# A change to a kernel

A Trainium2 kernel in raw Bass. Each change is traced through the code before it is run; then its result is given, and at the end why.

## The inputs

From the reference program:

~~~python
D_MODEL = 1024
BATCH = 1
SEQ = 1024
DEPTH = 1
MIX_WIDTH = D_MODEL
ATTN_WIDTH = MIX_WIDTH // 2
RET_WIDTH = MIX_WIDTH - ATTN_WIDTH
HEAD_DIM = 64
N_Q_HEADS = ATTN_WIDTH // HEAD_DIM
N_KV_HEADS = 2
GQA_GROUP = N_Q_HEADS // N_KV_HEADS
WINDOW = 128
BLOCK = 128
RET_HEADS = 4
RET_DK = RET_WIDTH // RET_HEADS
RET_DV = RET_WIDTH // RET_HEADS
CHUNK = 128
D_FF = 4 * D_MODEL
EPS = 1e-6
NEG_INF = -1e30
IN_SPLITS = (ATTN_WIDTH, N_KV_HEADS * HEAD_DIM, N_KV_HEADS * HEAD_DIM, RET_HEADS * RET_DK, RET_HEADS * RET_DK, RET_HEADS * RET_DV, RET_WIDTH)
IN_WIDTH = ATTN_WIDTH + 2 * N_KV_HEADS * HEAD_DIM + 2 * RET_HEADS * RET_DK + RET_HEADS * RET_DV + RET_WIDTH
kernel_name = 'hybrid_swa_sink_retention_adaln_block'
_drawn_inputs = setup_inputs
def setup_inputs(seed: int = 0) -> dict:
    key = jax.random.key(seed)
    ks = jax.random.split(key, 14)
    f32 = jnp.float32
    def normal(k, shape, scale):
        return jax.random.normal(k, shape, f32) * scale
    return {
        'x': normal(ks[0], (BATCH, SEQ, D_MODEL), 1.0),
        'c': normal(ks[1], (BATCH, D_MODEL), 1.0),
        'norm1_g': 1.0 + normal(ks[2], (DEPTH, D_MODEL), 0.05),
        'norm2_g': 1.0 + normal(ks[3], (DEPTH, D_MODEL), 0.05),
        'w_ada': normal(ks[4], (DEPTH, D_MODEL, 6 * D_MODEL), 0.5 * D_MODEL ** -0.5),
        'b_ada': normal(ks[5], (DEPTH, 6 * D_MODEL), 0.02),
        'w_in': normal(ks[6], (DEPTH, D_MODEL, IN_WIDTH), D_MODEL ** -0.5),
        'q_norm_g': 1.0 + normal(ks[7], (DEPTH, HEAD_DIM), 0.05),
        'k_norm_g': 1.0 + normal(ks[8], (DEPTH, HEAD_DIM), 0.05),
        'sinks': normal(ks[9], (DEPTH, N_Q_HEADS), 0.5),
        'ret_norm_g': 1.0 + normal(ks[10], (DEPTH, RET_WIDTH), 0.05),
        'w_out': normal(ks[11], (DEPTH, MIX_WIDTH, D_MODEL), MIX_WIDTH ** -0.5),
        'w_mlp1': normal(ks[12], (DEPTH, D_MODEL, D_FF), D_MODEL ** -0.5),
        'w_mlp2': normal(ks[13], (DEPTH, D_FF, D_MODEL), D_FF ** -0.5),
    }
def setup_inputs(seed=0):
    import zlib
    import numpy as np
    out = dict(_drawn_inputs(seed))
    spreads = {}
    factors = {'norm1_g': 3.787,
     'q_norm_g': 8.0,
     'k_norm_g': 8.0,
     'sinks': 200.0,
     'ret_norm_g': 7.364,
     'norm2_g': 8.0}
    for name, (base, spread) in spreads.items():
        noise = np.random.default_rng([zlib.crc32(name.encode()), seed]).standard_normal(out[name].shape)
        drawn = base * np.exp(spread * noise) if base else spread * noise
        out[name] = __import__('jax').numpy.asarray(drawn.astype(out[name].dtype))
    for name, factor in factors.items():
        out[name] = (out[name] * factor).astype(out[name].dtype)
    return out
~~~

## The kernel

This version passes the check below. Parts that the changes do not touch are left out, as marked.

~~~python
from contextlib import ExitStack
import concourse.bass as bass
from concourse import mybir
F32 = mybir.dt.float32
F32R = mybir.dt.float32r
ALU = mybir.AluOpType
ACT = mybir.ActivationFunctionType
AX_X = mybir.AxisListType.X
P = 128
D = 1024
S = 1024
KT = D // P
NB = S // P
HALF = 512
# ... lines 15 to 25 left out
HK = KT // 2
PAIRS = 16
CHUNK_PAIRS = 4
CHUNKS = PAIRS // CHUNK_PAIRS
# ... lines 30 to 34 left out
B11, B21, T2, T1, T3, B22, NT4 = range(7)
A11, A12, S2, S1, S3, S4, A22 = range(7)
# ... lines 37 to 40 left out
for _p in range(PAIRS):
    if AHEAD <= _p + 1 < PAIRS:
        SEQUENCE += [(_p + 1, A11), (_p + 1, A12)]
    SEQUENCE += [(_p, _i) for _i in up_order(_p)]
SEQUENCE += [(_w, _i) for _w in range(PAIRS, 2 * PAIRS) for _i in range(7)]
PRODUCT = {_wi: _n + 1 for _n, _wi in enumerate(SEQUENCE)}
SPLITS = [(0, A11), (0, A12), (0, S1), (0, S2), (0, S4), (0, S3), (0, A22)]
SPLITS += [(_w, _i) for _w in range(1, AHEAD) for _i in (A11, A12)]
for _w in range(2 * PAIRS):
    _a = _w + 2 if _w < PAIRS else _w + 1
# ... lines 51 to 75 stand in the diff
C_W = 1552
V_C, V_BADA, V_N1, V_N2, V_RET, V_QG, V_KG, V_ROWS = 0, 8, 56, 64, 72, 76, 77, 78
def shape_constants():
    import numpy as np
    c = np.zeros((P, C_W), np.float64)
# ... lines 81 to 94 left out
def hybrid_layer(nc, x, c, norm1_g, norm2_g, w_ada, b_ada, w_in, q_norm_g, k_norm_g, sinks,
                 ret_norm_g, w_out, w_mlp1, w_mlp2, consts, x_spill, out):
    ctx = ExitStack()
    with ctx:
        KB = 1024
        BASE = 16512
        ACTS, REG, WTS, TMPB, TMP = BASE, BASE + 64 * KB, BASE + 160 * KB, BASE + 184 * KB, BASE + 200 * KB
        def at(name, shape, off, dt=F32):
            return nc.alloc_sbuf_tensor_at(name, [P] + shape, dt, offset=off)
# ... lines 104 to 106 left out
        x1t = at("x1t", [KT, S], REG)
        CMB = {B11: (ACTS, ACTS + 8 * KB), B22: (ACTS + 16 * KB, ACTS + 24 * KB), B21: (ACTS + 32 * KB, ACTS + 40 * KB),
               T3: (ACTS + 48 * KB, ACTS + 56 * KB), T1: (REG + 32 * KB, REG + 40 * KB), T2: (REG + 48 * KB, REG + 64 * KB),
               NT4: (REG + 56 * KB, REG + 72 * KB)}
        cmb_hi = [at(f"cmb_hi{i}", [HK, HALF], CMB[i][0], F32R) for i in range(7)]
        cmb_lo = [at(f"cmb_lo{i}", [HK, HALF], CMB[i][1], F32R) for i in range(7)]
        cmb_f = [at(f"cmb_f{i}", [HK, HALF], CMB[i][1]) for i in range(7)]
        wm_hi = at("wm_hi", [7 * HK, P], REG + 80 * KB, F32R)
        wm_lo = at("wm_lo", [7 * HK, P], WTS + 8 * KB, F32R)
        wm_f = at("wm_f", [7 * HK, P], WTS + 8 * KB)
        RAW = [[[WTS + (4 * o + 2 * l) * KB for l in range(2)] for o in range(2)],
# ... lines 118 to 127 stand in the diff
        cst = at("cst", [C_W], TMP)
        small = {}
        o = TMP + C_W * 4
        for name, *shape in (("vec", V_ROWS), ("ct", KT), ("ada", 6 * KT), ("a1", KT), ("a2", KT), ("qg8", 1), ("eps", 1),
                             ("ss", NB), ("sd8", NB), ("rs8", NB), ("sink", NQ), ("nsink", NQ),
# ... lines 133 to 196 left out
        def sem(name):
            return ctx.enter_context(nc.semaphore(name))
# ... lines 199 to 235 left out
        s_ones = sem("ones_set")
        s_diag2, s_rinv2 = sem("x1_diag_ready"), sem("x1_rms_inverse_spread")
        s_h2, s_f2, s_act2 = sem("normed2"), sem("normed2_shifted"), sem("normed2_split")
        s_tf, s_th, s_tl = sem("normed2_sums"), sem("normed2_sums_hi"), sem("normed2_sums_split")
        s_rawm = [sem("mlp_raw_loaded_0"), sem("mlp_raw_loaded_1")]
# ... lines 241 to 250 stand in the diff
        out_t = out[0].rearrange("(b p) n -> p b n", p=P)
        block = ctx.enter_context(nc.Block())
        def wait(eng, s, v):
            if not isinstance(v, int) or v > 0:
                eng.wait_ge(s, v)
        def wait_used(eng, t):
            if t >= T_A:
                eng.wait_ge(s_mma, 3 if t == T_A else 2 * min(t - T_A + 1, N_OUT))
            elif t >= 0:
                eng.wait_ge(s_mmp, t + 1)
        def n_loads(t):
            return 2 if TQ <= t < TQ + GQA or T_A <= t < T_B else 1
        def loaded(t):
# ... lines 264 to 271 stand in the diff
            return 4 * (w - 1) + 2 * (i == A12)
        def blocks_of(i):
            return slice(HK * i, HK * (i + 1))
        def hi_of(w, i):
            return wo_lo[:, early_tile(w, i), :, :] if is_early(w, i) else wm_hi[:, blocks_of(i), :]
# ... lines 277 to 287 left out
        def up_bank(p, name):
            banks = ((0, 1, 7, 6), (4, 5, 1, 5))[p] if p < 2 else ((2, 3, 6, 1), (0, 7, 4, 5))[p % 2]
            return ps[:, banks["XWVY".index(name)], :]
# ... lines 291 to 299 left out
        def n_c11(p):
            return count(UP_SUMS, "c11", p)
# ... lines 302 to 305 left out
        def n_c12(p):
            return count(UP_SUMS, "c12", p)
        def n_c21(p):
            return count(UP_SUMS, "c21", p)
        def n_b11(p):
            return count(SQUARES, "b11", p)
        def n_b22(p):
            return count(SQUARES, "b22", p)
        def n_b12(p):
            return count(SQUARES, "b12", p)
# ... lines 316 to 324 stand in the diff
                ("Z", False, 0, 1), ("X", False, 1, 0))
        ACC1 = 0
        NU = NB * NKV
        T_ATT = TQ + GQA
# ... lines 329 to 340 left out
        def _(sp):
# ... lines 342 to 354 left out
            def load(slot, src, ks=KT):
                sp.dma_start(w_raw[:, slot, 0:ks, :], src).then_inc(s_raw[slot], 16)
# ... lines 357 to 405 left out
            def store(p, sem_done, dst, src):
                q, j = divmod(p, CHUNK_PAIRS)
                sp.dma_start(h_spill[q, dst, :, j, :].rearrange("i p n -> p i n"), stage[:, src, :]).then_inc(sem_done, 16)
            def store_b11(p):
                sp.wait_ge(s_sq, n_b11(p))
                store(p, s_stb11, slice(0, 1), slice(p % 2, p % 2 + 1))
# ... lines 412 to 461 stand in the diff
                        hidden_stored(0)
# ... lines 463 to 469 stand in the diff
                if w + 2 < 2 * PAIRS:
                    sp.wait_ge(s_wlm, SPLIT[w, A22])
# ... lines 472 to 483 stand in the diff
                    load_combination(q + 1, B21, early[1])
                if pp == CHUNK_PAIRS - 1 and q + 1 < CHUNKS:
                    for i in (T2, T1, T3, B22, NT4):
                        load_in_place(q + 1, i)
            for i in range(4):
                sp.wait_ge(s_ost, KT - 1 + i)
                m, half = ((6, 0), (7, 1), (6, 1), (7, 0))[i]
                blocks = slice(half * NB // 2, (half + 1) * NB // 2)
# ... lines 492 to 494 left out
        def _(pool):
# ... lines 496 to 504 left out
            pool.tensor_scalar(qg8[:, :], vec[:, V_QG:V_QG + 1], HEAD ** -0.5, vec[:, V_KG:V_KG + 1], ALU.mult,
                               ALU.mult).then_inc(s_vec, 1)
            pool.wait_ge(s_sink, 16)
            pool.tensor_scalar(nsink[:, :], sink[:, :], -1.0, None, ALU.mult).then_inc(s_vec, 1)
# ... lines 509 to 517 left out
            for u in range(4 * KT):
                load_ada2(u)
                if 2 <= u < KT + 2:
                    pool.dma_start(x_spill[u - 2], xt[:, u - 2, :]).then_inc(s_spill, 16)
            def back(m):
                pool.dma_start(x1t[:, m, :], x_spill[m]).then_inc(s_back[m], 16)
# ... lines 524 to 531 left out
            def q_decayed(n):
                wait(pool, s_o, n)
                pool.tensor_tensor(qd[:, :, :], proj[:, RQ:RQ + RH, tokens(n)],
                                   cst[:, C_QDEC:C_QDEC + RH * P].rearrange("p (h n) -> p h n", h=RH),
                                   ALU.mult).then_inc(s_qd, 1)
# ... lines 537 to 543 left out
            def weight_sum(w, i):
# ... lines 545 to 549 left out
                if i == S1:
                    pool.tensor_tensor(out, a21[:, :, :], raw_of(w)[1][1][:, :, :], ALU.add).then_inc(s_s, 1)
                elif i == S2:
                    pool.wait_ge(s_s, 4 * w + sum_order(w).index(S1) + 1)
                    pool.tensor_tensor(out, s1, a11[:, :, :], ALU.subtract).then_inc(s_s, 1)
                elif i == S4:
                    pool.wait_ge(s_s, 4 * w + sum_order(w).index(S2) + 1)
                    pool.tensor_tensor(out, a12[:, :, :], s2, ALU.subtract).then_inc(s_s, 1)
                else:
                    pool.tensor_tensor(out, a11[:, :, :], a21[:, :, :], ALU.subtract).then_inc(s_s, 1)
            pool.wait_ge(s_ot, NB)
            pool.memset(ones[:, :], 1.0).then_inc(s_ones, 1)
            for half in range(2):
                for m in range(KT - 1):
                    u = half * KT + m
                    pool.wait_ge(s_sq2, u + 1)
                    if m:
                        pool.wait_ge(s_sqa, n_sqa(u) - 1)
                        pool.tensor_tensor(sqa[:, half, :], sqa[:, half, :], sq2[:, u % 2, :], ALU.add).then_inc(s_sqa, 1)
# ... lines 569 to 581 left out
        def _(pe):
# ... lines 583 to 710 left out
            for t in range(2, N_PROJ):
                slot, u = t % 2, t - T_ATT
# ... lines 713 to 938 left out
            for w in range(PAIRS, 2 * PAIRS):
                d = w - PAIRS
                q, pp = divmod(d, CHUNK_PAIRS)
# ... lines 942 to 969 left out
        def _(act):
# ... lines 971 to 1136 left out
            def weight_hi(w, i):
                out = hi_of(w, i)
                if i in (A11, A12, A22):
                    raw_loaded(act, w)
                    slot_free(act, w, i)
                    o, l = ((0, 0), (0, 1), (1, 1))[(A11, A12, A22).index(i)]
                    act.activation(out, raw_of(w)[o][l][:, :, :], ACT.Copy).then_inc(s_whm, 1)
                else:
                    act.wait_ge(s_s, 4 * w + sum_order(w).index(i) + 1)
                    act.activation(out, wm_f[:, blocks_of(i), :], ACT.Copy).then_inc(s_whm, 1)
# ... lines 1147 to 1150 left out
            def norm2_first():
# ... lines 1152 to 1154 left out
                shifted(cmb_hi[B11 if k < HK else B21][:, k % HK, :]).then_inc(s_f2, 1)
                unit[0] += 1
            def norm2_second():
                k = unit[0] - KT
                act.wait_ge(s_h2, unit[0] + 1)
                if k < HK:
                    shifted(cmb_f[T3][:, k, :]).then_inc(s_f2, 1)
                else:
                    shifted(cmb_f[B22][:, k - HK, :])
                    shifted(cmb_hi[B22][:, k - HK, :]).then_inc(s_f2, 1)
                unit[0] += 1
            def sums_hi(n, i, part):
                act.wait_ge(s_tf, n)
                if i in (T2, NT4):
                    act.wait_ge(s_pd, PRODUCT[1 if i == T2 else 2, A12])
                h = halves_of(part)
                act.activation(cmb_hi[i][:, h, :], cmb_f[i][:, h, :], ACT.Copy).then_inc(s_th, 1)
            for b in range(2 * N_OUT):
# ... lines 1173 to 1184 left out
                act.activation(sq2[:, b % 2, :], x1t[:, m, HALVES[half]], ACT.Square).then_inc(s_sq2, 1)
# ... lines 1186 to 1193 left out
            def e1(p):
                act.wait_ge(s_pd, PRODUCT[p, A11])
                if p == 0:
                    act.wait_ge(s_ss2, 2)
                if p >= 2:
                    act.wait_ge(s_tt, 4 * (p - 2) + 1)
                    act.wait_ge(s_stb11, 16 * p)
                act.activation(stage[:, p % 2, :], up_bank(p, "X"), ACT.Copy).then_inc(s_ec, 1)
            def e5(p):
                act.wait_ge(s_pd, PRODUCT[p, S1])
                if p:
                    act.wait_ge(s_tt, 4 * (p - 1) + 3)
                    act.wait_ge(s_stb22, 16 * p)
                act.activation(stage[:, ST_B22, :], up_bank(p, "V"), ACT.Copy).then_inc(s_ec, 1)
            def e2(p):
                act.wait_ge(s_cd, n_e25(p))
                if p:
                    act.wait_ge(s_tt, 4 * (p - 1) + 4)
                    act.wait_ge(s_stb21, 16 * p)
                act.activation(stage[:, ST_B21, :], up_bank(p, "X"), ACT.Copy).then_inc(s_ec, 1)
            def hidden_hi(p):
                act.wait_ge(s_tt, 4 * p + 3)
                if p == 0:
# ... lines 1217 to 1223 stand in the diff
                act.wait_ge(s_pd, PRODUCT[PAIRS - 1 + CHUNK_PAIRS * q, i])
                for part in range(2):
                    act.activation(cmb_hi[i][:, halves_of(part), :], src[:, halves_of(part), :], ACT.Copy).then_inc(s_ch, 1)
            for _ in range(3):
                norm2_second()
            sums_hi(1, T1, 0)
            norm2_second()
            e1(0)
# ... lines 1232 to 1234 left out
            sums_hi(3, T3, 0)
            norm2_second()
            norm2_second()
            sums_hi(5, T3, 1)
            e1(1)
            sums_hi(4, T2, 0)
            sums_hi(6, T2, 1)
            e5(0)
            sums_hi(7, NT4, 0)
# ... lines 1244 to 1270 stand in the diff
            def stage_out(m):
                act.wait_ge(s_ftr, 2 * m + 2)
                if m == 4:
                    act.wait_ge(s_wlm, SPLIT[2 * PAIRS - 1, A22])
                act.activation(ost[m][:, :, :].rearrange("p (h b) n -> p h (b n)", h=2),
                               ps[:, TURN_BANK:TURN_BANK + 2, :], ACT.Copy).then_inc(s_ost, 1)
            for w in range(PAIRS, 2 * PAIRS):
# ... lines 1278 to 1283 stand in the diff
                    combination_hi(q, B22)
                if ends:
                    combination_hi(q + 1, B11)
                if more:
                    weight_hi(w + 1, A12)
                if pp == 0:
                    combination_hi(q, NT4)
                if ends:
                    combination_hi(q + 1, B21)
                if q == CHUNKS - 1 and pp:
                    stage_out(2 * pp - 2)
                if more:
                    weight_hi(w + 1, S3)
                    weight_hi(w + 1, S1)
                if q == CHUNKS - 1 and pp:
# ... lines 1299 to 1304 stand in the diff
            for i, (m, half, bank) in enumerate(((6, 0, TURN_BANK), (7, 1, TURN_BANK + 1), (6, 1, LAST_BANK),
                                                  (7, 0, LAST_BANK + 1))):
                act.wait_ge(s_ftr, 2 * (KT - 2) + i + 1)
                act.activation(flat(ost[m][:, half * NB // 2:(half + 1) * NB // 2, :]), ps[:, bank, :],
                               ACT.Copy).then_inc(s_ost, 1)
        @block.vector
        def _(dve):
# ... lines 1312 to 1316 left out
            def split_lo(t, slot):
                ks = k_tiles(t)
                dve.wait_ge(s_whi, t + 1)
                if t >= T_B:
                    m = t - T_B
                    dve.tensor_tensor(wo_lo[:, m, :, :], w_raw[:, slot, 0:ks, :], wo_hi[:, m, :, :].bitcast(F32),
                                      ALU.subtract).then_inc(s_wlo, 1)
                    return
                if t == 2:
                    dve.tensor_tensor(we_lo[:, 0, :, :], w_raw[:, 0, :, :], we_hi[:, 0, :, :].bitcast(F32),
                                      ALU.subtract).then_inc(s_wlo, 1)
                    return
                dve.tensor_tensor(w_lo[:, slot, 0:ks, :], w_raw[:, slot, 0:ks, :], w_hi[:, slot, 0:ks, :].bitcast(F32),
                                  ALU.subtract).then_inc(s_wlo, 1)
# ... lines 1331 to 1335 left out
            def ada_step(j, k, row, s_row, u):
                dve.wait_ge(s_row, u)
                if k == 0:
                    dve.tensor_scalar(j, row, ct[:, 0:1], None, ALU.mult).then_inc(s_acc, 1)
                else:
                    dve.scalar_tensor_tensor(out=j, in0=row, scalar=ct[:, k:k + 1], in1=j,
                                             op0=ALU.mult, op1=ALU.add).then_inc(s_acc, 1)
            def rms_diag(half):
# ... lines 1344 to 1346 left out
                dve.tensor_tensor(diag[:, rows, :], ident.unsqueeze(1).broadcast_to([P, HK, P]),
                                  rs8[:, rows].unsqueeze(2).broadcast_to([P, HK, P]), ALU.mult).then_inc(s_diag, 1)
# ... lines 1349 to 1358 left out
            def ada_vector(j, bank, turned):
                dst = ada[:, j * KT:(j + 1) * KT]
                dve.wait_ge(s_adat, turned)
                dve.tensor_reduce(dst, ps[:, bank:bank + 2, :].rearrange("p b (m r) -> p (b m) r", r=P), AX_X,
                                  ALU.add).then_inc(s_adar, 1)
# ... lines 1364 to 1372 left out
            def modulation(k):
                shift, scale = ada[:, k:k + 1], ada[:, KT + k:KT + k + 1]
                dve.wait_ge(s_col, k + 1)
                dve.scalar_tensor_tensor(out=scale, in0=ps[:, 6 + k % 2, 1:2], scalar=1.0,
                                         in1=vec[:, V_BADA + KT + k:V_BADA + KT + k + 1], op0=ALU.add,
                                         op1=ALU.add).then_inc(s_a1, 1)
                dve.tensor_tensor(shift, ps[:, 6 + k % 2, 0:1], vec[:, V_BADA + k:V_BADA + k + 1], ALU.add).then_inc(s_a1, 1)
                dve.wait_ge(s_a1, 3 * k + 1)
                dve.tensor_tensor(a1[:, k:k + 1], scale, vec[:, V_N1 + k:V_N1 + k + 1], ALU.mult).then_inc(s_a1, 1)
                dve.wait_ge(s_a1, 3 * k + 3)
            def scaled(k, half):
# ... lines 1384 to 1386 left out
                dve.scalar_tensor_tensor(out=ht1[:, k % 2, HALVES[half]], in0=xt[:, k, HALVES[half]], scalar=a1[:, k:k + 1],
                                         in1=rbc[:, HALVES[half]], op0=ALU.mult, op1=ALU.mult).then_inc(s_t1, 1)
            def modulated_lo(k):
                for half in range(2):
                    dve.wait_ge(s_hi1, 2 * k + half + 1)
                    dve.scalar_tensor_tensor(out=act_lo[:, k, HALVES[half]], in0=ht1[:, k % 2, HALVES[half]],
                                             scalar=ada[:, k:k + 1], in1=act_hi[:, k, HALVES[half]].bitcast(F32),
                                             op0=ALU.add, op1=ALU.subtract).then_inc(s_act1, 1)
# ... lines 1395 to 1548 left out
            for n in range(1, NB + 1):
# ... lines 1550 to 1563 left out
                if n == 1:
                    dve.wait_ge(s_evp, RG + RH)
                    for h in range(RH):
                        dve.tensor_scalar(proj[:, RG + h, :], proj[:, RG + h, :], vec[:, V_RET + h:V_RET + h + 1],
                                          None, ALU.mult).then_inc(s_gate, 1)
# ... lines 1569 to 1576 left out
            def weight_lo(w, i):
                dve.wait_ge(s_whm, SPLIT[w, i])
                if i in (A11, A12, A22):
                    o, l = ((0, 0), (0, 1), (1, 1))[(A11, A12, A22).index(i)]
                    src = raw_of(w)[o][l][:, :, :]
                else:
                    dve.wait_ge(s_s, 4 * w + sum_order(w).index({S1: S2, S2: S4}.get(i, i)) + 1)
                    src = wm_f[:, blocks_of(i), :]
                dve.tensor_tensor(lo_of(w, i), src, hi_of(w, i).bitcast(F32), ALU.subtract).then_inc(s_wlm, 1)
            unit = [0]
            def normed2():
# ... lines 1588 to 1592 left out
                dve.scalar_tensor_tensor(out=ht2[:, u % 2, :], in0=x1t[:, k, HALVES[half]], scalar=a2[:, k:k + 1],
                                         in1=ps[:, 6, :], op0=ALU.mult, op1=ALU.mult).then_inc(s_h2, 1)
                unit[0] += 1
            def norm2_diag(half):
# ... lines 1597 to 1599 left out
                dve.tensor_tensor(diag2[:, :, :], ident.unsqueeze(1).broadcast_to([P, HK, P]),
                                  rs2[:, half, :].unsqueeze(2).broadcast_to([P, HK, P]), ALU.mult).then_inc(s_diag2, 1)
            def norm2_lo(n):
                dve.wait_ge(s_f2, 2 * n + 2)
                i, h = (B11 if n < 2 else B21), halves_of(n % 2)
                dve.tensor_tensor(cmb_lo[i][:, h, :], cmb_f[T2 if n < 2 else NT4][:, h, :], cmb_hi[i][:, h, :].bitcast(F32),
                                  ALU.subtract).then_inc(s_act2, 1)
# ... lines 1607 to 1610 left out
            for b in range(2 * N_OUT):
# ... lines 1612 to 1615 left out
                dve.scalar_tensor_tensor(out=x1t[:, m, HALVES[half]], in0=ps[:, b % 4, :],
                                         scalar=ada[:, 2 * KT + m:2 * KT + m + 1], in1=x1t[:, m, HALVES[half]],
                                         op0=ALU.mult, op1=ALU.add).then_inc(s_evb, 1)
# ... lines 1619 to 1627 left out
            def sums_f(i, part):
                h = halves_of(part)
                t1, t2, t3, b22, nt4 = (cmb_f[c][:, h, :] for c in (T1, T2, T3, B22, NT4))
                if i == T1:
                    dve.wait_ge(s_f2, KT + 2 * part + 2)
                    dve.tensor_tensor(t1, t3, t2, ALU.subtract).then_inc(s_tf, 1)
                elif i == T3:
                    dve.wait_ge(s_f2, KT + HK + 2 * part + 2)
                    dve.tensor_tensor(t3, b22, t3, ALU.subtract).then_inc(s_tf, 1)
                elif i == T2:
                    dve.wait_ge(s_tf, 2 * part + 3)
                    dve.tensor_tensor(t2, t3, t2, ALU.add).then_inc(s_tf, 1)
                else:
                    dve.wait_ge(s_tf, 2 * part + 4)
                    dve.tensor_tensor(nt4, nt4, t2, ALU.subtract).then_inc(s_tf, 1)
            def sums_lo(n, i, part):
                wait(dve, s_th, n)
                h = halves_of(part)
                dve.tensor_tensor(cmb_lo[i][:, h, :], cmb_f[i][:, h, :], cmb_hi[i][:, h, :].bitcast(F32),
                                  ALU.subtract).then_inc(s_tl, 1)
            def c11(p):
                dve.wait_ge(s_pd, PRODUCT[p, A12])
                dve.wait_ge(s_ec, n_e1(p))
                dve.tensor_tensor(stage[:, p % 2, :], up_bank(p, "W"), stage[:, p % 2, :], ALU.add).then_inc(s_cd, 1)
            def e25(p):
                dve.wait_ge(s_pd, PRODUCT[p, S2])
                dve.wait_ge(s_ec, n_e5(p))
                dve.tensor_tensor(stage[:, ST_B22, :], up_bank(p, "X"), stage[:, ST_B22, :], ALU.add).then_inc(s_cd, 1)
            def c22(p):
                dve.wait_ge(s_cd, n_e25(p))
                dve.tensor_tensor(stage[:, ST_B22, :], up_bank(p, "Y"), stage[:, ST_B22, :], ALU.add).then_inc(s_cd, 1)
# ... lines 1659 to 1680 stand in the diff
                dve.wait_ge(s_sq, n_b21(p))
                dve.wait_ge(s_tt, 4 * p + 3)
                wait(dve, s_stb21, 16 * p)
                dve.tensor_tensor(stage[:, ST_NT4, :], stage[:, ST_B21, :], stage[:, ST_T2, :], ALU.subtract).then_inc(s_tt, 1)
# ... lines 1685 to 1691 stand in the diff
                src = early[(B11, B21).index(i)] if q and i in (B11, B21) else cmb_f[i]
                h = halves_of(part)
                dve.tensor_tensor(cmb_lo[i][:, h, :], src[:, h, :], cmb_hi[i][:, h, :].bitcast(F32),
                                  ALU.subtract).then_inc(s_clo, 1)
            def both_lo(q, i):
                combination_lo(q, i, 0)
                combination_lo(q, i, 1)
# ... lines 1699 to 1722 left out
            sums_f(NT4, 1)
            sums_lo(6, T2, 1)
            sums_lo(0, B22, 0)
            sums_lo(0, B22, 1)
            sums_lo(7, NT4, 0)
            e25(0)
            c22(0)
            sums_lo(8, NT4, 1)
            weight_lo(1, S3)
# ... lines 1732 to 1789 stand in the diff
            def last_pair():
                p = PAIRS - 1
                squared(ST_B22, n_c22(p))
# ... lines 1793 to 1799 stand in the diff
                yield
                squared(ST_B21, n_c21(p))
                last_sum(p)
                yield
                hidden_lo(p)
                yield
            def add_product(w, i):
                bank, _, o, half = DOWN[i]
                m, e = 2 * ((w - PAIRS) % CHUNK_PAIRS) + o, 7 * (w - PAIRS) + i
                if (w, i) == (PAIRS + CHUNK_PAIRS - 1, 0):
                    dve.wait_ge(s_x1in, 16)
                dve.wait_ge(s_pd, PRODUCT[w, i])
                wait(dve, s_evd, e)
                dve.scalar_tensor_tensor(out=x1t[:, m, HALVES[half]], in0=down_bank(w, bank),
                                         scalar=ada[:, 5 * KT + m:5 * KT + m + 1], in1=x1t[:, m, HALVES[half]],
                                         op0=ALU.mult, op1=ALU.add).then_inc(s_evd, 1)
            remains = last_pair()
# ... lines 1817 to 1830 stand in the diff
                elif more:
                    weight_lo(w + 1, A12)
# ... lines 1833 to 1842 stand in the diff
                elif w == PAIRS + 1:
# ... lines 1844 to 1857 stand in the diff
                add_product(w, 5)
                if w == PAIRS + 1:
                    next(remains)
                if more:
                    weight_lo(w + 1, S1)
# ... lines 1863 to 1872 stand in the diff
    import numpy as np
    import concourse.bacc as bacc
    from concourse.bass_utils import run_bass_kernel_spmd as run
    nc = bacc.Bacc("TRN2", target_bir_lowering=False, num_devices=1)
# ... lines 1877 to 1883 left out
    args.append(nc.dram_tensor("x_spill", (KT, P, S), F32, kind="Internal").ap())
# ... lines 1885 to 1888 left out
~~~

## The check

Each version is built for the chip and then run in the instruction-level simulator with its race detector on. The run must end, and the outputs must be finite and agree with the reference within bounds. A version can fail by a data race, a semaphore race, a deadlock, NaN or inf, wrong values, a read of memory that it has not written, or a refusal by the build. The simulator fills memory that was never written with NaN and refuses most reads of bytes that still belong to an earlier tile.

## Change 1, to the kernel above

~~~diff
--- before.py
+++ after.py
@@ -51,25 +51,25 @@
     if AHEAD <= _a < 2 * PAIRS and _w != PAIRS - 1:
         SPLITS += [(_a, A11), (_a, A12)]
     if _w + 1 < 2 * PAIRS:
-        SPLITS += [(_w + 1, _i) for _i in (S3, S1, S2, S4, A22)]
+        SPLITS += [(_w + 1, _i) for _i in ((S3, S1, S2, S4, A22) if _w else (S3, S1, A22, S2, S4))]
 SPLIT = {_wi: _n + 1 for _n, _wi in enumerate(SPLITS)}
 UP_COPIES = [("e1", 0), ("e1", 1), ("e5", 0), ("e2", 0), ("e5", 1), ("e2", 1), ("e1", 2)]
 UP_SUMS = [("e25", 0), ("c22", 0), ("c11", 1), ("c11", 0), ("c12", 0), ("e25", 1), ("c22", 1), ("c21", 0), ("c12", 1),
            ("c21", 1), ("c11", 2)]
-SQUARES = [("b22", 0), ("b11", 0), ("b12", 0), ("b21", 0), ("b22", 1), ("b11", 1), ("b12", 1), ("b11", 2)]
+SQUARES = [("b22", 0), ("b11", 0), ("b12", 0), ("b21", 0), ("b22", 1), ("b11", 1), ("b12", 1)]
 for _p in range(2, PAIRS):
     _more = _p + 1 < PAIRS
     UP_COPIES += [("e1", _p + 1)] * _more + [("e5", _p), ("e2", _p)]
     UP_SUMS += [("c11", _p + 1)] * _more + [("e25", _p), ("c22", _p), ("c12", _p), ("c21", _p)]
-    SQUARES += [("b21", _p - 1)] + [("b11", _p + 1)] * _more + [("b22", _p), ("b12", _p)]
+    SQUARES += [("b21", _p - 1)] + [("b11", 2)] * (_p == 2) + [("b11", _p + 1)] * _more + [("b22", _p), ("b12", _p)]
 SQUARES += [("b21", PAIRS - 1)]
 def count(table, name, p):
     return table.index((name, p)) + 1
 def sum_order(w):
     return (S1, S2, S4, S3) if w == 0 else (S3, S1, S2, S4) if w == 1 else (S1, S3, S2, S4)
-STORED = (B11, B22, B21, NT4)
-STORED_SPLIT = (T1, T2, T3)
-PIECES = (B11, B21, B22, NT4)
+STORED = (B11, B22, T3, B21, NT4)
+STORED_SPLIT = (T1, T2)
+PIECES = (B11, B21, T3, B22, NT4)
 C_ID, C_BLK, C_DIST, C_DEC, C_QDEC, C_KDEC = 0, 128, 256, 512, 1024, 1536
 C_CHUNK = 1540
 C_SLOPE = 1544
@@ -118,10 +118,8 @@
                [[REG + 94 * KB, WTS + 22 * KB], [TMP + KB, TMP + 3 * KB]]]
         raw = [[[at(f"raw{b}{o}{l}", [HK, P], RAW[b][o][l]) for l in range(2)] for o in range(2)] for b in range(2)]
         stage = at("stage", [8, HALF], TMPB)
+        sums_high = at("sums_high", [len(STORED_SPLIT), HALF], REG + 28 * KB, F32R)
         early = [at(f"early{i}", [HK, HALF], TMPB + 8 * i * KB) for i in range(2)]
-        sums_low = at("sums_low", [3, HALF], TMPB + 6 * KB, F32R)
-        sums_high = at("sums_high", [3, HALF], REG + 24 * KB, F32R)
-        b12 = at("b12", [HALF], REG + 30 * KB)
         w_raw = at("w_raw", [2, KT, P], WTS)
         w_hi = at("w_hi", [2, KT, P], WTS + 8 * KB, F32R)
         w_lo = at("w_lo", [2, KT, P], WTS + 16 * KB, F32R)
@@ -241,10 +239,10 @@
         s_s, s_whm, s_wlm = sem("weight_sums"), sem("mlp_weights_hi"), sem("mlp_weights_split")
         s_pd, s_ec, s_cd = sem("product_done"), sem("product_copied"), sem("up_sum_done")
         s_sq, s_tt = sem("squares_written"), sem("hidden_sums_written")
-        s_stb11, s_stb22, s_stb21 = sem("b11_stored"), sem("b22_stored"), sem("b21_stored")
+        s_stb11, s_stb22, s_stt, s_stb21 = (sem("b11_stored"), sem("b22_stored"), sem("hidden_sums_stored"), sem("b21_stored"))
         s_hth, s_htl = sem("hidden_sums_hi"), sem("hidden_sums_lo")
         s_sth, s_stl = sem("hidden_sums_hi_stored"), sem("hidden_sums_lo_stored")
-        s_x1out, s_x1in = sem("x1_tiles_spilled"), sem("x1_tiles_back")
+        s_x1out, s_x1in = sem("x1_tile_spilled"), sem("x1_tile_back")
         s_cl = [sem(f"combination_loaded_{i}") for i in range(7)]
         s_ch, s_clo, s_evd = sem("combination_hi"), sem("combination_split"), sem("down_product_added")
         s_ftr, s_ost = sem("final_transposed"), sem("out_staged")
@@ -264,8 +262,9 @@
             return 16 * sum(n_loads(v) for v in range(t % 2, t + 1, 2))
         def k_tiles(t):
             return HK if T_A <= t < T_M else KT
-        h_spill = nc.dram_tensor("h_spill", (CHUNKS, 4, P, CHUNK_PAIRS, HALF), F32, kind="Internal").ap()
-        t_spill = nc.dram_tensor("t_spill", (CHUNKS, 6, P, CHUNK_PAIRS, HALF), F32, kind="Internal").ap()
+        h_spill = nc.dram_tensor("h_spill", (CHUNKS, len(STORED), P, CHUNK_PAIRS, HALF), F32, kind="Internal").ap()
+        split_spill = nc.dram_tensor("split_spill", (CHUNKS, 2, len(STORED_SPLIT), P, CHUNK_PAIRS, HALF), F32,
+                                     kind="Internal").ap()
         def is_early(w, i):
             return w in (1, 2) and i in (A11, A12)
         def early_tile(w, i):
@@ -316,9 +315,9 @@
         def n_b21(p):
             return count(SQUARES, "b21", p)
         ST_B22, ST_T1, ST_T2, ST_T3, ST_B21, ST_NT4 = 2, 3, 4, 5, 6, 7
-        B12 = "b12"
+        SPLIT_SLOTS = slice(ST_T2 + 1 - len(STORED_SPLIT), ST_T2 + 1)
         def piece(q, i, part):
-            return 8 * q + 2 * PIECES.index(i) + part + 1
+            return 2 * len(PIECES) * q + 2 * PIECES.index(i) + part + 1
         def halves_of(part):
             return slice(2 * part, 2 * part + 2)
         DOWN = (("X", True, 0, 0), ("W", True, 0, 0), ("X", False, 0, 1), ("Z", True, 1, 1), ("X", False, 1, 1),
@@ -412,50 +411,61 @@
             def store_b22(p):
                 sp.wait_ge(s_sq, n_b22(p))
                 store(p, s_stb22, slice(1, 2), slice(ST_B22, ST_B22 + 1))
-            def store_split(p, sem_done, ready, dst, src):
-                q, j = divmod(p, CHUNK_PAIRS)
-                sp.wait_ge(ready, p + 1)
-                sp.dma_start(t_spill[q, dst, :, j, :].rearrange("i p n -> p i n"), src[:, :, :].bitcast(F32)).then_inc(sem_done, 16)
             def store_sums(p):
-                store_split(p, s_sth, s_hth, slice(0, 3), sums_high)
-                store_split(p, s_stl, s_htl, slice(3, 6), sums_low)
+                sp.wait_ge(s_tt, 4 * p + 3)
+                store(p, s_stt, slice(2, 3), slice(ST_T3, ST_T3 + 1))
             def store_b21(p):
                 sp.wait_ge(s_tt, 4 * p + 4)
-                store(p, s_stb21, slice(2, 4), slice(ST_B21, ST_NT4 + 1))
+                store(p, s_stb21, slice(len(STORED) - 2, len(STORED)), slice(ST_B21, ST_NT4 + 1))
+            def store_split(p):
+                q, j = divmod(p, CHUNK_PAIRS)
+                sp.wait_ge(s_hth, p + 1)
+                sp.dma_start(split_spill[q, 0, :, :, j, :].rearrange("i p n -> p i n"),
+                             sums_high[:, :, :].bitcast(F32)).then_inc(s_sth, 16)
+                sp.wait_ge(s_htl, p + 1)
+                sp.dma_start(split_spill[q, 1, :, :, j, :].rearrange("i p n -> p i n"),
+                             stage[:, SPLIT_SLOTS, :]).then_inc(s_stl, 16)
             def load_combination(q, i, dst):
                 sp.dma_start(dst[:, :, :], h_spill[q, STORED.index(i)]).then_inc(s_cl[i], 16)
             def load_in_place(q, i):
                 sp.wait_ge(s_pd, PRODUCT[PAIRS - 1 + CHUNK_PAIRS * q, i])
                 if i in STORED_SPLIT:
                     n = STORED_SPLIT.index(i)
-                    sp.dma_start(cmb_hi[i][:, :, :].bitcast(F32), t_spill[q, n]).then_inc(s_cl[i], 16)
-                    sp.dma_start(cmb_lo[i][:, :, :].bitcast(F32), t_spill[q, 3 + n]).then_inc(s_cl[i], 16)
+                    sp.dma_start(cmb_hi[i][:, :, :].bitcast(F32), split_spill[q, 0, n]).then_inc(s_cl[i], 16)
+                    sp.dma_start(cmb_lo[i][:, :, :].bitcast(F32), split_spill[q, 1, n]).then_inc(s_cl[i], 16)
                 else:
                     load_combination(q, i, cmb_f[i])
             def hidden_stored(q):
-                for s in (s_stb11, s_stb22, s_sth, s_stl, s_stb21):
+                for s in (s_stb11, s_stb22, s_stt, s_stb21, s_sth, s_stl):
                     sp.wait_ge(s, 16 * CHUNK_PAIRS * (q + 1))
             sp.wait_ge(s_evb, 2 * N_OUT)
-            sp.dma_start(x_spill[KT - 2:KT].rearrange("k p n -> p k n"), x1t[:, KT - 2:KT, :]).then_inc(s_x1out, 16)
+            sp.dma_start(x_spill[KT - 1], x1t[:, KT - 1, :]).then_inc(s_x1out, 16)
             for p in range(PAIRS):
                 if p == PAIRS - 1:
                     load_in_place(0, T1)
                 sp.wait_ge(s_wlm, SPLIT[p, A22])
+                if p == 1:
+                    sp.wait_ge(s_s, 4 * p + 4)
                 load_pair(p + 2)
                 if p == PAIRS - 1:
                     load_in_place(0, T3)
+                    load_in_place(0, T2)
                 if p:
+                    store_sums(p - 1)
                     store_b21(p - 1)
-                    store_sums(p - 1)
+                    if p > 1:
+                        store_split(p - 1)
                 if p == 0:
                     store_b22(0)
                     store_b11(0)
                     continue
                 if p == 1:
+                    store_split(0)
                     store_b22(1)
                     store_b11(1)
+                    continue
+                if p == 2:
                     store_b11(2)
-                    continue
                 if p + 1 < PAIRS:
                     store_b11(p + 1)
                     if p == PAIRS - 2:
@@ -463,7 +473,7 @@
                         load_in_place(0, B11)
                         load_in_place(0, B21)
                     store_b22(p)
-            for i in (T2, B22, NT4):
+            for i in (B22, NT4):
                 load_in_place(0, i)
             for w in range(PAIRS, 2 * PAIRS):
                 q, pp = divmod(w - PAIRS, CHUNK_PAIRS)
@@ -472,12 +482,14 @@
                     load_pair(w + 2)
                 if w == PAIRS + 1:
                     store_b22(PAIRS - 1)
+                    store_sums(PAIRS - 1)
                     store_b21(PAIRS - 1)
-                    store_sums(PAIRS - 1)
+                if w == PAIRS + 2:
+                    store_split(PAIRS - 1)
                     sp.wait_ge(s_sth, 16 * PAIRS)
-                    sp.dma_start(x1t[:, KT - 2:KT, :], x_spill[KT - 2:KT].rearrange("k p n -> p k n")).then_inc(s_x1in, 16)
+                    sp.dma_start(x1t[:, KT - 1, :], x_spill[KT - 1]).then_inc(s_x1in, 16)
                 if pp == 1 and q + 1 < CHUNKS:
-                    hidden_stored(q + 1 if q else CHUNKS - 1)
+                    hidden_stored(q + 1)
                     if q:
                         sp.wait_ge(s_clo, piece(q, B21, 1))
                     load_combination(q + 1, B11, early[0])
@@ -1217,7 +1229,7 @@
                     act.wait_ge(s_h2, 2 * KT)
                     act.wait_ge(s_x1out, 16)
                 wait(act, s_sth, 16 * p)
-                act.activation(sums_high[:, :, :], stage[:, ST_T1:ST_T3 + 1, :], ACT.Copy).then_inc(s_hth, 1)
+                act.activation(sums_high[:, :, :], stage[:, SPLIT_SLOTS, :], ACT.Copy).then_inc(s_hth, 1)
             def combination_hi(q, i):
                 act.wait_ge(s_cl[i], 16 * (q + 1))
                 src = early[(B11, B21).index(i)] if q and i in (B11, B21) else cmb_f[i]
@@ -1244,27 +1256,32 @@
             sums_hi(8, NT4, 1)
             e2(0)
             for p in range(PAIRS):
-                if p == 1:
-                    weight_hi(1, A22)
-                    e5(1)
-                    hidden_hi(0)
-                elif p:
+                if p >= 2:
                     weight_hi(p, A22)
+                    if p == 2:
+                        e1(2)
                     if p + 1 < PAIRS:
                         e1(p + 1)
-                    hidden_hi(p - 1)
+                        hidden_hi(p - 1)
+                if p:
                     e5(p)
+                if p == 1:
+                    hidden_hi(0)
                 if p and p + 1 < PAIRS:
                     weight_hi(p + 2, A11)
                     weight_hi(p + 2, A12)
                 weight_hi(p + 1, S3)
                 weight_hi(p + 1, S1)
-                if p:
+                if p == 0:
+                    weight_hi(1, A22)
+                elif p + 1 < PAIRS:
                     e2(p)
-                if p == 1:
-                    e1(2)
+                else:
+                    hidden_hi(p - 1)
                 weight_hi(p + 1, S2)
                 weight_hi(p + 1, S4)
+                if p == PAIRS - 1:
+                    e2(p)
                 if p == PAIRS - 2:
                     combination_hi(0, B11)
                     combination_hi(0, B21)
@@ -1278,6 +1295,8 @@
                 q, pp = divmod(w - PAIRS, CHUNK_PAIRS)
                 more, ends = w + 1 < 2 * PAIRS, pp == CHUNK_PAIRS - 1 and q + 1 < CHUNKS
                 weight_hi(w, A22)
+                if pp == 0:
+                    combination_hi(q, T3)
                 if more:
                     weight_hi(w + 1, A11)
                 if pp == 0:
@@ -1299,6 +1318,7 @@
                     stage_out(2 * pp - 1)
                 if more:
                     weight_hi(w + 1, S2)
+                if more:
                     weight_hi(w + 1, S4)
                 if w == PAIRS + 1:
                     hidden_hi(PAIRS - 1)
@@ -1659,22 +1679,21 @@
             def c12(p):
                 dve.wait_ge(s_pd, PRODUCT[p, S4])
                 dve.wait_ge(s_ec, n_e2(p))
-                if p == 0:
-                    dve.wait_ge(s_x1out, 16)
-                dve.tensor_tensor(b12[:, :], up_bank(p, "V"), stage[:, ST_B21, :], ALU.add).then_inc(s_cd, 1)
+                wait(dve, s_stt, 16 * p)
+                dve.tensor_tensor(stage[:, ST_T3, :], up_bank(p, "V"), stage[:, ST_B21, :], ALU.add).then_inc(s_cd, 1)
             def c21(p):
                 dve.wait_ge(s_pd, PRODUCT[p, A22])
                 dve.tensor_tensor(stage[:, ST_B21, :], up_bank(p, "Y"), stage[:, ST_B21, :], ALU.add).then_inc(s_cd, 1)
             def squared(slot, done):
                 dve.wait_ge(s_cd, done)
-                v = b12[:, :] if slot == B12 else stage[:, slot, :]
-                dve.scalar_tensor_tensor(out=v, in0=v, scalar=0.0, in1=v, op0=ALU.max, op1=ALU.mult).then_inc(s_sq, 1)
+                dve.scalar_tensor_tensor(out=stage[:, slot, :], in0=stage[:, slot, :], scalar=0.0, in1=stage[:, slot, :],
+                                         op0=ALU.max, op1=ALU.mult).then_inc(s_sq, 1)
             def hidden_sums(p):
-                b11, b22 = stage[:, p % 2, :], stage[:, ST_B22, :]
+                b11, b12, b22 = stage[:, p % 2, :], stage[:, ST_T3, :], stage[:, ST_B22, :]
                 dve.wait_ge(s_sq, n_b12(p))
                 wait(dve, s_stl, 16 * p)
-                dve.tensor_tensor(stage[:, ST_T1, :], b12[:, :], b11, ALU.subtract).then_inc(s_tt, 1)
-                dve.tensor_tensor(stage[:, ST_T3, :], b22, b12[:, :], ALU.subtract).then_inc(s_tt, 1)
+                dve.tensor_tensor(stage[:, ST_T1, :], b12, b11, ALU.subtract).then_inc(s_tt, 1)
+                dve.tensor_tensor(stage[:, ST_T3, :], b22, b12, ALU.subtract).then_inc(s_tt, 1)
                 dve.wait_ge(s_tt, 4 * p + 1)
                 dve.tensor_tensor(stage[:, ST_T2, :], b22, stage[:, ST_T1, :], ALU.subtract).then_inc(s_tt, 1)
             def last_sum(p):
@@ -1685,7 +1704,7 @@
             def hidden_lo(p):
                 dve.wait_ge(s_hth, p + 1)
                 dve.wait_ge(s_tt, 4 * p + 4)
-                dve.tensor_tensor(sums_low[:, :, :], stage[:, ST_T1:ST_T3 + 1, :], sums_high[:, :, :].bitcast(F32),
+                dve.tensor_tensor(stage[:, SPLIT_SLOTS, :].bitcast(F32R), stage[:, SPLIT_SLOTS, :], sums_high[:, :, :].bitcast(F32),
                                   ALU.subtract).then_inc(s_htl, 1)
             def combination_lo(q, i, part):
                 dve.wait_ge(s_ch, piece(q, i, part))
@@ -1732,58 +1751,60 @@
             c11(1)
             c11(0)
             weight_lo(1, S1)
+            weight_lo(1, A22)
             c12(0)
             squared(ST_B22, n_c22(0))
             squared(0, n_c11(0))
-            squared(B12, n_c12(0))
+            weight_lo(1, S2)
+            squared(ST_T3, n_c12(0))
             hidden_sums(0)
-            weight_lo(1, S2)
             weight_lo(1, S4)
-            weight_lo(1, A22)
             e25(1)
             c22(1)
-            weight_lo(3, A11)
-            weight_lo(3, A12)
             c21(0)
             squared(ST_B21, n_c21(0))
             last_sum(0)
+            weight_lo(3, A11)
+            weight_lo(3, A12)
+            hidden_lo(0)
             squared(ST_B22, n_c22(1))
             squared(1, n_c11(1))
             weight_lo(2, S3)
             weight_lo(2, S1)
-            hidden_lo(0)
             c12(1)
-            squared(B12, n_c12(1))
+            squared(ST_T3, n_c12(1))
             weight_lo(2, S2)
             c21(1)
-            c11(2)
-            squared(0, n_c11(2))
             for p in range(2, PAIRS):
                 weight_lo(p, S4)
-                if p == PAIRS - 1:
-                    both_lo(0, B11)
                 weight_lo(p, A22)
                 hidden_sums(p - 1)
                 squared(ST_B21, n_c21(p - 1))
                 last_sum(p - 1)
+                if p == 2:
+                    c11(2)
+                    squared(0, n_c11(2))
                 if p + 1 < PAIRS:
                     c11(p + 1)
                     squared((p + 1) % 2, n_c11(p + 1))
                     hidden_lo(p - 1)
                     weight_lo(p + 2, A11)
                     weight_lo(p + 2, A12)
+                else:
+                    both_lo(0, B11)
                 e25(p)
                 c22(p)
                 if p + 1 < PAIRS:
                     squared(ST_B22, n_c22(p))
                     weight_lo(p + 1, S3)
                     c12(p)
-                    squared(B12, n_c12(p))
+                    squared(ST_T3, n_c12(p))
                 else:
                     both_lo(0, B21)
-                    hidden_lo(p - 1)
                     weight_lo(p + 1, S3)
                 weight_lo(p + 1, S1)
+                if p + 1 == PAIRS:
+                    hidden_lo(p - 1)
                 weight_lo(p + 1, S2)
                 if p + 1 < PAIRS:
                     c21(p)
@@ -1793,7 +1814,7 @@
                 yield
                 c12(p)
                 yield
-                squared(B12, n_c12(p))
+                squared(ST_T3, n_c12(p))
                 c21(p)
                 yield
                 hidden_sums(p)
@@ -1817,14 +1838,18 @@
             for w in range(PAIRS, 2 * PAIRS):
                 q, pp = divmod(w - PAIRS, CHUNK_PAIRS)
                 more, ends = w + 1 < 2 * PAIRS, pp == CHUNK_PAIRS - 1 and q + 1 < CHUNKS
-                if w > PAIRS:
-                    weight_lo(w, S4)
-                    weight_lo(w, A22)
+                weight_lo(w, S4)
+                weight_lo(w, A22)
+                if pp == 0:
+                    combination_lo(q, T3, 0)
                 add_product(w, 0)
-                if pp and more:
+                if pp == 0:
+                    combination_lo(q, T3, 1)
+                elif more:
                     weight_lo(w + 1, A11)
                 add_product(w, 1)
                 if pp == 0:
+                    weight_lo(w + 1, A11)
                     combination_lo(q, B22, 0)
                 elif ends:
                     both_lo(q + 1, B11)
@@ -1833,10 +1858,7 @@
                 add_product(w, 2)
                 if pp == 0:
                     combination_lo(q, B22, 1)
-                    if w == PAIRS:
-                        weight_lo(w, S4)
-                        weight_lo(w, A22)
-                    combination_lo(q, NT4, 0)
+                    weight_lo(w + 1, A12)
                 elif ends:
                     weight_lo(w + 1, A12)
                     both_lo(q + 1, B21)
@@ -1844,14 +1866,11 @@
                     next(remains)
                 add_product(w, 3)
                 if pp == 0:
-                    combination_lo(q, NT4, 1)
-                    weight_lo(w + 1, A11)
+                    both_lo(q, NT4)
                 elif w == PAIRS + 1:
                     next(remains)
                 add_product(w, 4)
-                if pp == 0:
-                    weight_lo(w + 1, A12)
-                elif w == PAIRS + 1:
+                if w == PAIRS + 1:
                     next(remains)
                 if more:
                     weight_lo(w + 1, S3)
@@ -1863,10 +1882,10 @@
                 add_product(w, 6)
                 if w == PAIRS + 1:
                     next(remains)
+                if w == PAIRS + 2:
+                    next(remains)
                 if more:
                     weight_lo(w + 1, S2)
-                if w == PAIRS + 1:
-                    next(remains)
 _INS = ["x", "c", "norm1_g", "norm2_g", "w_ada", "b_ada", "w_in", "q_norm_g", "k_norm_g", "sinks", "ret_norm_g",
         "w_out", "w_mlp1", "w_mlp2"]
 def kernel(**inputs):
~~~

### Trace

1. Inventory, in diff order.
- Tables: for w=1, `SPLITS` becomes S3, S1, A22, S2, S4. `("b11", 2)` moves after `("b21", 1)`. T3 moves from `STORED_SPLIT` to `STORED` and enters `PIECES`.
- Buffers: `sums_low` and `b12` go. `sums_high` becomes two slots at REG+28 KB.
- Semaphores: `s_stt` is new. The two x1 names change.
- DRAM: `h_spill` has five rows. `split_spill` replaces `t_spill`.
- `SPLIT_SLOTS` is new, and `piece` is scaled by `len(PIECES)`.
- SP: `store_sums` stores T3 and `store_split` stores T1/T2. `hidden_stored` waits on six semaphores. One x1 tile is spilled instead of two. The last split store goes to w=PAIRS+2. The wait before the early loads becomes `hidden_stored(q + 1)`.
- ACT: `hidden_hi` works on two slots. A22, e1, e2 and `hidden_hi` are reordered, and `combination_hi(q, T3)` is added.
- DVE: b12 lives in `ST_T3`, `hidden_lo` writes in place, and calls are reordered. The last `next(remains)` goes to w=PAIRS+2.

2. Layout. `stage` is eight slots of 512*4 = 2 KB at TMPB: slots 0/1 b11, 2 b22, 3 T1, 4 T2, 5 T3, 6 b21, 7 NT4. `SPLIT_SLOTS` = slice(3, 5), so T1 and T2 in the order of `STORED_SPLIT`. `sums_high` takes 4 KB, REG+28 to REG+32 KB. `x1t` has 4 KB tiles from REG, so tile 7 covers those bytes exactly, and `x_spill[KT - 1]` is the one tile that needs saving. `hidden_hi(0)` waits `s_x1out` 16. This closes.

3. Does b12 survive in slot 5? `c12(p)` writes it after `s_stt` 16p, so T3 of pair p-1 has been stored. `hidden_sums` writes T1 from b12 first, then writes T3 = b22 - b12 in place. T2 needs only b22 and T1. The in-place form reads and writes equal elements, so nothing is lost. For p=1, `s_stt` 16 comes from `store_sums(0)` at SP p=1, after `s_tt` 3. Its source is pair 0's sums, which DVE writes before `c12(1)`. No cycle.

4. Row numbers. `STORED` = B11, B22, T3, B21, NT4. Stores use rows 0, 1, 2 and 3:5, with slots 6:8 for the last two. Loads use `STORED.index(i)`, so they agree. `STORED_SPLIT` loads highs from `split_spill[q, 0, n]` and lows from `[q, 1, n]`, as `store_split` writes them.

5. Pieces. Ten per chunk: B11 1,2; B21 3,4; T3 5,6; B22 7,8; NT4 9,10. ACT at pp=0 issues T3, B22, NT4, after B11 and B21 of that chunk. DVE takes T3, B22, NT4 in the same order. Counts match.

6. Weight order at w=1. ACT gives S3, S1, A22, S2, S4 in its p=0 trip, and DVE gives S3, S1, A22, S2, S4. The numbers agree with `SPLITS`. With A22 split early, could `load_pair(3)` overwrite raw tiles that Pool still sums? SP waits `s_s` 8 at p=1, which is the end of the four sums of w=1. That closes it.

7. Squares. DVE runs b21(1), b11(2), b11(3), b22(2), b12(2) at p=2, and the table appends the same. UP_COPIES still has e1(2) before e1(3), as ACT p=2 does.

8. Waits for the two-slot split. `hidden_sums(p)` waits `s_stl` 16p before overwriting T1/T2, and `hidden_hi(p)` waits `s_sth` 16p. `store_split(13)` is issued at SP p=14, so `hidden_sums(14)` on DVE at p=15 is satisfied. `store_split(14)` is issued at SP p=15 after `load_in_place(0, T2)`, which needs PRODUCT[15, S2]. The splits feeding that product stand in the p=14 trips, before hidden sums 14. No cycle shows.

9. The last pair. `last_pair` has six parts. At w=17 `next` runs after products 2, 3, 4, 5 and 6, so five parts run through `last_sum(15)`. `hidden_lo(15)` is resumed at w=18, after product 6. It reads and writes slots 3 and 4. ACT's `hidden_hi(15)` reads slots 3 and 4 at the end of the w=17 trip. SP's `store_split(15)` reads them at w=18.

10. Can the early loads touch those slots meanwhile? `early[0]` is 8 KB at TMPB, slots 0 to 3; `early[1]` is at TMPB+8 KB, slots 4 to 7. SP at w=17 (q=0, pp=1) runs `store_b22(15)`, `store_sums(15)` and `store_b21(15)`, which waits `s_tt` 64. It then runs `hidden_stored(q + 1)` = `hidden_stored(1)`, whose waits are 16*4*2 = 128 on each of six semaphores. Eight pairs satisfy that, and by now 15 pairs of each kind have been issued. `if q:` is false. Then `load_combination(1, B11, early[0])` and `load_combination(1, B21, early[1])` go out.

11. Does anything else hold those loads? `s_tt` 64 orders them after the hidden sums, not after `hidden_hi(15)` (`s_hth` 16), nor after `hidden_lo(15)` (`s_htl` 16), nor after the reads by `store_split(15)`, which stands later in SP's program. The removed count, `CHUNKS - 1`, asked for 256 on each store semaphore, meaning all sixteen pairs. With 128, the DMA writes slot 3 through `early[0]` and slot 4 through `early[1]` while ACT reads them and DVE rewrites them, with no semaphore between. The DVE write comes a whole w=18 product sequence later, so it can also destroy loaded B11 block 3 and B21 block 0.

12. The same loads against the stores just issued: `store_b22(15)` reads slot 2, `store_sums(15)` slot 5, `store_b21(15)` slots 6 and 7. Their completions would be counts of 256, and the wait is 128. The Trainium skill's DMA page says that two DMAs on one queue or engine are not ordered and only the completion semaphore orders them, so queue position gives nothing.

13. For q=1 and q=2 the waits are 192 and 256, and staging has ended by then; those trips do not repair q=0. The x1 tile reload waits `s_sth` 256 and is one tile; `add_product` for its first use (w=19, item 0) waits `s_x1in`.

14. Weighing. No printed line shows a deadlock before w=17, and no operand is plainly illegal. The loads over stage slots 0 to 7 are unordered on every schedule, since the wait is already met by count. Wrong values may follow from the same place, but the race detector should meet the unordered accesses first. The forecast is a data race on the stage / early bytes at w=PAIRS+1.

Verdict before the run: it fails with a data race (chance of passing: 4 in 100).

### Result

The version deadlocked.

~~~text
DeadlockException: Deadlock detected!
simulate(): machine quiescent with 8 timeline(s) still parked — deadlock:
  Core 0: ACT waits for SP, SP waits for ACT.
  Core 0: ACT is stuck at I-7760 (Activation, kernel.py:1213): b11_stored (Sem232) is 32 and must be >= 48. SP I-355 (DMACopy, kernel.py:407) would add 16, but comes 2 instructions after I-351, where SP is stuck; 13 more instructions would add to it.
  Core 0: SP is stuck at I-351 (DMACopy, kernel.py:423): hidden_sums_hi (Sem236) is 1 and must be >= 2. ACT I-7763 (Activation, kernel.py:1232) would add 1, but comes 2 instructions after I-7760, where ACT is stuck; 14 more instructions would add to it.
  Core 0: PL is stuck at I-953 (EventSemaphore, just before kernel.py:569): product_done (Sem227) is 21 and must be >= 22. PE I-4079 (Matmult, kernel.py:598) would add 1, but comes 12 instructions after I-4067, where PE is stuck; 202 more instructions would add to it.
  Core 0: DVE is stuck at I-9855 (TensorTensor, kernel.py:1671): product_copied (Sem228) is 7 and must be >= 8. ACT I-7760 (Activation, kernel.py:1213) would add 1, but ACT is stuck at it; 40 more instructions would add to it.
  Core 0: PE is stuck at I-4067 (EventSemaphore, just before kernel.py:596): product_copied (Sem228) is 7 and must be >= 9. ACT I-7760 (Activation, kernel.py:1213) would add 1, but ACT is stuck at it; 40 more instructions would add to it.
~~~

## Trying a fix

ACT stands in `e1(3)`: `s_stb11` is 32 and must reach 16*3 = 48, which only `store_b11(2)` supplies. SP stands before it, in `store_split(1)`, where `s_hth` is 1 and must be 2; `hidden_hi(1)` follows `e1(3)` on ACT. DVE awaits copy 8, `e1(3)`, in `c11(3)`, so square b11(2) is already issued. The change put `store_split(p - 1)` ahead of `store_b11(2)`. Later pairs escape: `e1(p + 1)` needs `store_b11(p)`, issued one SP trip earlier. The repair must issue `store_b11(2)` before `store_split(1)`; ACT and DVE orders, with their tables, then stay. Steps 10 to 12 found a hidden race: `hidden_stored(1)` leaves pair 15's stage slots unprotected. Asking 256 at w=17 would block SP before its own `store_split(15)`, so those loads must follow it at w=18.

~~~diff
--- before.py
+++ after.py
@@ -454,4 +454,6 @@
                     store_sums(p - 1)
                     store_b21(p - 1)
+                    if p == 2:
+                        store_b11(2)
                     if p > 1:
                         store_split(p - 1)
@@ -465,6 +467,4 @@
                     store_b11(1)
                     continue
-                if p == 2:
-                    store_b11(2)
                 if p + 1 < PAIRS:
                     store_b11(p + 1)
@@ -489,6 +489,6 @@
                     sp.wait_ge(s_sth, 16 * PAIRS)
                     sp.dma_start(x1t[:, KT - 1, :], x_spill[KT - 1]).then_inc(s_x1in, 16)
-                if pp == 1 and q + 1 < CHUNKS:
-                    hidden_stored(q + 1)
+                if pp == (1 if q else 2) and q + 1 < CHUNKS:
+                    hidden_stored(q + 1 if q else CHUNKS - 1)
                     if q:
                         sp.wait_ge(s_clo, piece(q, B21, 1))
~~~

`store_b11(2)` needs only the square DVE has issued, so `s_stb11` reaches 48 and `e1(3)`, `hidden_hi(1)` and `store_split(1)` follow. At w=18 the six waits for 256 put every stage read and `hidden_lo(15)` before the early loads. SP then holds until DVE ends w=18, but raw tiles for w=19 and w=20 were requested earlier, and the loaded B11 is first wanted at w=19. The risk is another fault in unrun trips or left-out PE waits. Chance of passing: 82 in 100.

The patched version passed the check.

The run confirms that the cycle is gone and that the version passes; it was not run on a chip. The patch cures the fault: one store moves ahead of the split store. The move of chunk 1's early loads to w=18 was not tested alone, and it gives up their issue at w=17. "Only `store_b11(2)` supplies" is too strong: later b11 stores add too, but stand behind it on SP.

## Why change 1 failed

Each engine passes its waits in program order, so an increment cannot arrive while its issuer is held at an earlier wait. The order of the code and the message show this. Before the change `store_b11(2)` stood in trip p=1, ahead of the second wait on the highs.

The second fault, shown by the code, has its own rule. A DMA's write must be ordered after every earlier use of the bytes that it overwrites, and a count already met by older pairs orders nothing of the last pair.

A chip would hang on the cycle too: the Trainium skill's debugging page names unsatisfiable semaphore waits as a cause of hangs.

The trace in hindsight. Step 8 went wrong. It tested `store_split(13)` and `store_split(14)` only and ended "No cycle shows", assuming that the first trips behaved alike. Step 7 had even noted `e1(2)` before `e1(3)` without reading the `s_stb11` wait. Step 14's "No printed line shows a deadlock before w=17" is false. Writing SP's p=2 order beside ACT's would have shown the cycle.

Two details are also wrong, without bearing on the result. In step 10, when the early loads go out, sixteen b11, b22, T3 and b21 stores have been issued, and only the split stores stand at fifteen pairs. In step 13, item 0 of w=19 carries the `s_x1in` wait but has `o` = 0 and so updates tile 6; the reloaded tile 7 is first updated by item 3.

Step 12's "queue position gives nothing" is too strong. Within one ring, that is one queue of one DMA engine, a later packet's write comes after an earlier packet's read; nothing is ordered across engines, over which a DMA's packets may be spread. The race with `hidden_hi(15)` and `hidden_lo(15)` in step 11 does not rest on it.

The fault in steps 10 and 11 is supported by the code, but the failing run stopped before reaching it. The patched version lacks it: for q=0 it loads at pp=2, after `store_split(PAIRS - 1)`, and `hidden_stored(CHUNKS - 1)` asks for 256 on all six semaphores.

To carry over. When an instruction that waits on or increments a semaphore is moved in an engine's program, list the waits and increments of the engines concerned in order, for the special first trips as well as the steady ones. Check that no increment that another engine needs before it can satisfy a wait stands behind that wait.
